# A change to a kernel

A Trainium2 kernel in Tile for eight cores. Each change is traced through the code before it is run; then its result is given, and at the end why.

## The inputs

From the reference program:

~~~python
D_MODEL = 1024
BATCH = 1
SEQ = 256
DEPTH = 2
N_A = DEPTH // 2
N_B = DEPTH - N_A
N_HEADS = 8
HEAD_DIM = D_MODEL // (2 * N_HEADS)
V_DIM = 2 * HEAD_DIM
CONV_WIDTH = 3
N_GROUPS = 4
EXPERTS_PER_GROUP = 4
N_EXPERTS = N_GROUPS * EXPERTS_PER_GROUP
TOP_K = 2
D_EXPERT = D_MODEL // 2
Q_BLOCK = 128
EPS = 1e-6
NEG_INF = -1e30
kernel_name = "yoco_shortconv_diffattn_hmoe_adaln"
_drawn_inputs = setup_float32
def setup_float32(seed: int = 0) -> dict:
    key = jax.random.key(0)
    ks = iter(jax.random.split(key, 40))
    D = D_MODEL
    f32 = jnp.float32
    def nrm(shape, s):
        return jax.random.normal(next(ks), shape, f32) * s
    return {
        "x": nrm((BATCH, SEQ, D), 1.0),
        "c": nrm((BATCH, D), 1.0),
        "mod_w": nrm((DEPTH, D, 6 * D), 0.5 * D ** -0.5),
        "mod_b": nrm((DEPTH, 6 * D), 0.02),
        "norm_mix_g": 1.0 + nrm((DEPTH, D), 0.02),
        "norm_ffn_g": 1.0 + nrm((DEPTH, D), 0.02),
        "conv_in_w": nrm((N_A, D, 3 * D), D ** -0.5),
        "conv_w": nrm((N_A, CONV_WIDTH, D), CONV_WIDTH ** -0.5),
        "conv_b": nrm((N_A, D), 0.02),
        "conv_out_w": nrm((N_A, D, D), D ** -0.5),
        "kv_mod_w": nrm((D, 2 * D), 0.5 * D ** -0.5),
        "kv_mod_b": nrm((2 * D,), 0.02),
        "kv_norm_g": 1.0 + nrm((D,), 0.02),
        "kv_w": nrm((D, 2 * D), D ** -0.5),
        "q_w": nrm((N_B, D, D), D ** -0.5),
        "lam_q1": nrm((N_B, HEAD_DIM), 0.1),
        "lam_k1": nrm((N_B, HEAD_DIM), 0.1),
        "lam_q2": nrm((N_B, HEAD_DIM), 0.1),
        "lam_k2": nrm((N_B, HEAD_DIM), 0.1),
        "subln_g": 1.0 + nrm((N_B, V_DIM), 0.02),
        "o_w": nrm((N_B, D, D), D ** -0.5),
        "router_group_w": nrm((DEPTH, D, N_GROUPS), D ** -0.5),
        "router_group_b": nrm((DEPTH, N_GROUPS), 0.01),
        "router_exp_w": nrm((DEPTH, D, N_EXPERTS), D ** -0.5),
        "router_exp_b": nrm((DEPTH, N_EXPERTS), 0.01),
        "exp_w1": nrm((DEPTH, N_EXPERTS, D, D_EXPERT), D ** -0.5),
        "exp_w3": nrm((DEPTH, N_EXPERTS, D, D_EXPERT), D ** -0.5),
        "exp_w2": nrm((DEPTH, N_EXPERTS, D_EXPERT, D), D_EXPERT ** -0.5),
        "final_norm_g": 1.0 + nrm((D,), 0.02),
    }
def setup_float32(seed=0):
    import zlib
    import numpy as np
    out = dict(_drawn_inputs(seed))
    spreads = {}
    factors = {'norm_mix_g': 3.212,
     'norm_ffn_g': 3.769,
     'conv_b': 6.073,
     'kv_mod_b': 5.704,
     'kv_norm_g': 8.0,
     'lam_q1': 4.506,
     'lam_k1': 5.762,
     'lam_q2': 4.751,
     'lam_k2': 8.0,
     'subln_g': 7.807,
     'router_group_b': 6.49,
     'router_exp_b': 7.587,
     'final_norm_g': 2.743}
    for name, (base, spread) in spreads.items():
        noise = np.random.default_rng([zlib.crc32(name.encode()), seed]).standard_normal(out[name].shape)
        drawn = base * np.exp(spread * noise) if base else spread * noise
        out[name] = __import__('jax').numpy.asarray(drawn.astype(out[name].dtype))
    for name, factor in factors.items():
        out[name] = (out[name] * factor).astype(out[name].dtype)
    return out
def setup_inputs():
    return {k: jnp.asarray(v).astype(jnp.bfloat16) for k, v in setup_float32(0).items()}
~~~

## The kernel

This version passes the check below. Parts that the changes do not touch are left out, as marked.

~~~python
import math
from concourse import mybir
import concourse.bass as bass
ALL = ("core_a", "core_b", "hbm")
G = [list(range(8))]
BF = mybir.dt.bfloat16
F32 = mybir.dt.float32
F16 = mybir.dt.float16
ALU = mybir.AluOpType
AF = mybir.ActivationFunctionType
AX = mybir.AxisListType
EPS = 1e-6
LAMBDA_INIT = 0.8 - 0.6 * math.exp(-0.3)
CAP = 64
LIM = CAP
YS = 16.0
def input_shard_spec():
    return {
        "kv_mod_w": (None, ALL),
        "kv_mod_b": (ALL,),
        "conv_w": (None, None, ALL),
        "conv_b": (None, ALL),
        "conv_out_w": (None, None, ALL),
        "q_w": (None, None, ALL),
        "o_w": (None, None, ALL),
        "router_group_w": (None, ALL, None),
        "router_exp_w": (None, ALL, None),
    }
def kernel(tc, ins, outs):
    nc = tc.nc
    V, S, P, T = nc.vector, nc.scalar, nc.gpsimd, nc.tensor
    import contextlib
    with contextlib.ExitStack() as st:
        wp = st.enter_context(tc.sbuf_pool(name="wp", bufs=1))
        sb = st.enter_context(tc.sbuf_pool(name="sb", bufs=1))
        ps = st.enter_context(tc.psum_pool(name="ps", bufs=1))
        st.enter_context(tc.manual_schedule())
        def sbt(shape, dt, name, tag=None):
            return sb.tile(shape, dt, name=name, tag=tag or name)
        def p1(shape, dt=F32):
            return ps.tile(shape, dt, name="b1", tag="b1", bufs=8)
        x_sb = wp.tile([128, 2, 1024], BF, name="x_sb")
        c_sb = wp.tile([128, 8], BF, name="c_sb")
        parA = wp.tile([36, 128], BF, name="parA")
        parB = wp.tile([17, 128], BF, name="parB")
        mbr = wp.tile([1, 1792], BF, name="mbr")
        lam4 = wp.tile([4, 64], BF, name="lam4")
        modwa = [wp.tile([128, 8, 256], BF, name=f"modwa{l}", tag="modwa") for l in range(2)]
        modwb = [wp.tile([128, 8, 512], BF, name=f"modwb{l}", tag="modwb") for l in range(2)]
        kvmw = wp.tile([128, 8, 256], BF, name="kvmw")
        ciw = wp.tile([128, 8, 3, 128], BF, name="ciw")
        cow = wp.tile([128, 8, 128], BF, name="cow")
        w1 = [[wp.tile([128, 8, 512], BF, name=f"w1_{l}{e}") for e in range(2)] for l in range(2)]
        w3 = [[wp.tile([128, 8, 512], BF, name=f"w3_{l}{e}") for e in range(2)] for l in range(2)]
        w2 = [[wp.tile([128, 4, 1024], BF, name=f"w2_{l}{e}") for e in range(2)] for l in range(2)]
        qw = wp.tile([128, 8, 128], BF, name="qw")
        kvw = wp.tile([128, 8, 2, 128], BF, name="kvw")
        ow = wp.tile([128, 8, 128], BF, name="ow")
# ... lines 59 to 66 left out
        pid = nc.partition_id()
        LAG = 3
        bulk = []
        gate = [None]
        def dep(ins_, on):
            tc.add_manual_dep(ins_.ins, on.ins.name, mybir.DependencyInfo(mybir.DependencyClass.Sync, mybir.DependencyReason.DATA), reason="load order")
        def load(out, in_):
            d = nc.sync.dma_start(out=out, in_=in_)
            if len(bulk) >= LAG:
                dep(d, bulk[-LAG])
            if gate[0] is not None:
                dep(d, gate[0])
                gate[0] = None
            bulk.append(d)
        def small(out, in_):
            nc.sync.dma_start(out=out, in_=in_)
        def rows(ap):
            return ap.rearrange("(k p) n -> p k n", p=128)
        def expert(n, l, e):
            return ins[n][l, bass.ds(e, 1)].rearrange("o k n -> (o k) n")
        def load_moda(l):
            load(modwa[l][:], ins["mod_w"][l, :, bass.ds(pid * 256, 256)].rearrange("(p k) n -> p k n", p=128))
        def load_modb(l):
            m = ins["mod_w"][l, :, bass.ds(pid * 512 + 2048, 512)].rearrange("(p k) n -> p k n", p=128)
            for h in range(2):
                load(modwb[l][:, h * 4 : (h + 1) * 4, :], m[:, h * 4 : (h + 1) * 4, :])
        def load_ciw(i, k0=0, k1=8):
            load(ciw[:, k0:k1, i, :], rows(ins["conv_in_w"][0, :, bass.ds(pid * 128 + 1024 * i, 128)])[:, k0:k1, :])
        def load_cow(k0, k1):
            load(cow[:, k0:k1, :], rows(ins["conv_out_w"][0])[:, k0:k1, :])
        def load_kv(i):
            load(kvw[:, :, i, :], rows(ins["kv_w"][:, bass.ds(pid * 128 + 1024 * i, 128)]))
        def load_up(l, e, pieces=range(4)):
            for i in pieces:
                t, n, h = ((w1, "exp_w1"), (w3, "exp_w3"))[i // 2] + (i % 2,)
                load(t[l][e][:, h * 4 : (h + 1) * 4, :], rows(expert(n, l, pid * 2 + e))[:, h * 4 : (h + 1) * 4, :])
        def load_up_rows(l, e, i, k0, k1):
            t, n = ((w1, "exp_w1"), (w3, "exp_w3"))[i]
            load(t[l][e][:, k0:k1, :], rows(expert(n, l, pid * 2 + e))[:, k0:k1, :])
        def load_down(l, e, pieces=range(2)):
            for h in pieces:
                load(w2[l][e][:, h * 2 : (h + 1) * 2, :], rows(expert("exp_w2", l, pid * 2 + e))[:, h * 2 : (h + 1) * 2, :])
        def behind(ins_):
            gate[0] = ins_
        load_moda(0)
        load_ciw(1)
        load_ciw(2, 0, 4)
        S.dma_start(out=mbr[:, 0:256], in_=ins["mod_b"][0:1, bass.ds(pid * 256, 256)])
        S.dma_start(out=parA[0:16, :], in_=ins["norm_mix_g"].rearrange("l (j p) -> (l j) p", p=128))
        R_NM, R_CW, R_CB, R_NF = 0, 16, 19, 20
        ones_f = sbt([128, 128], F32, "ones_f")
        V.memset(ones_f[:], 1.0)
        ones_b = sbt([128, 128], BF, "ones_b")
# ... lines 120 to 137 left out
        salls = []
# ... lines 139 to 157 left out
        rw = wp.tile([128, 2, 20], BF, name="rw")
        rb = wp.tile([128, 2, 20], BF, name="rb")
        id_b = sbt([128, 128], BF, "id_b")
# ... lines 161 to 172 left out
        S.dma_start(out=mbr[:, 256:768], in_=ins["mod_b"][0:1, bass.ds(pid * 512 + 2048, 512)])
# ... lines 174 to 180 left out
        V.scalar_tensor_tensor(xsq[:, 1, :], x_sb[:, 1, :], 1.0, x_sb[:, 1, :], op0=ALU.mult, op1=ALU.mult, accum_out=xss[:, 1:2])
        def gemv(out, parts):
            tiles = [(w, b0, j) for w, b0, n in parts for j in range(n)]
            for i, (w, b0, j) in enumerate(tiles):
                T.matmul(out[:, i, :], mbr[:, b0 + j * 128 : b0 + (j + 1) * 128], one2[:], start=i == 0, stop=False)
            for h in range(2):
                for i, (w, b0, j) in enumerate(tiles):
                    for k in range(4 * h, 4 * h + 4):
                        T.matmul(out[:, i, :], w[:, k, j * 128 : (j + 1) * 128], cact[:, k, :], start=False, stop=k == 7 and i == len(tiles) - 1)
        def gather(pairs, inside=None):
            with tc.collective(replica_groups=G, shared_outs=[o for o, _ in pairs], sems=len(pairs)) as cc:
                if inside:
                    inside()
                for (o, i), sem in zip(pairs, cc.sems):
                    inc = cc.remote_dma_broadcast_einops(o, i, remote_sem=sem, repeat="R p f -> S p R f")
                    assert inc == 16
                for (o, i), sem in zip(pairs, cc.sems):
                    cc.wait_inc(sem, 16, acquire=[o])
        def warm(n):
            if not n:
                return
            wt = p1([128, 128])
            for _ in range(n):
                T.matmul(wt[:], ones_b[:], ones_b[:], start=True, stop=True)
# ... lines 205 to 249 left out
        for k in range(8):
            if k in (2, 6):
                S.activation(h0[:, k, :], xnT[:, k, :], AF.Identity, bias=b0[:, k : k + 1], scale=a0[:, k : k + 1])
            else:
                (P if k in (3, 7) else V).tensor_scalar(h0[:, k, :], xnT[:, k, :], a0[:, k : k + 1], b0[:, k : k + 1], op0=ALU.mult, op1=ALU.add)
        cwd = sbt([128, 3, 128], F16, "cwd")
        for w in range(3):
            V.tensor_scalar(cwd[:, w, :], id_h[:], fm[:, R_CW + w : R_CW + w + 1], None, op0=ALU.mult)
        cbs = sbt([128, 1], F32, "cbs")
        V.tensor_scalar(cbs[:], fm[:, R_CB : R_CB + 1], 1.0 / YS, None, op0=ALU.mult)
        L1 = {}
        def late_params():
            ptb = p1([128, 17], BF)
            T.transpose(ptb[:], parB[:], id_b[0:17, 0:17])
            fmB = sbt([128, 17], F32, "fmB")
            V.tensor_copy(fmB[:], ptb[:])
            V.tensor_copy(gown[:, 2:3], fmB[:, bass.ds(pid + 9, 1)])
            gsub = sbt([128, 1], F32, "gsub")
            V.tensor_scalar(gsub[:], fmB[:, 8:9], 1.0 - LAMBDA_INIT, None, op0=ALU.mult)
            lp4 = p1([64, 4], BF)
            T.transpose(lp4[:], lam4[:], id_b[0:4, 0:4])
            lt4 = sbt([64, 4], F32, "lt4")
            V.tensor_copy(lt4[:], lp4[:])
            lt = sbt([64, 2], F32, "lt")
            V.tensor_mul(lt[:], lt4[:, 0:2], lt4[:, 2:4])
            lsp = p1([128, 2])
            T.matmul(lsp[:], ones_f[0:64, :], lt[:], start=True, stop=True)
            le = sbt([128, 2], F32, "le")
            S.activation(le[:], lsp[:], AF.Exp)
            neglam = sbt([128, 1], F32, "neglam")
            V.scalar_tensor_tensor(neglam[:], le[:, 1:2], -LAMBDA_INIT, le[:, 0:1], op0=ALU.add, op1=ALU.subtract)
            L1.update(gsub=gsub, fmB=fmB, neglam=neglam)
        up = [p1([128, 256]) for _ in range(3)]
        korder = range(8)
        for i in (1, 2, 0):
            for k in korder:
                T.matmul(up[i][:], ciw[:, k, i, :], h0[:, k, :], start=k == 0, stop=k == 7)
        cg = sbt([128, 256], F32, "cg")
        S.activation(cg[:], up[1][:], AF.Copy, scale=1.0 / YS)
        V.tensor_mul(z[:, 2:258], up[2][:], cg[:])
        bg = sbt([128, 256], F32, "bg", tag="zc")
# ... lines 291 to 324 left out
        xT = sbt([128, 256], F32, "xT0", tag="x3T")
# ... lines 326 to 331 left out
        def own_columns(l, mb):
            own = sbt([128, 4], F32, f"own{l}")
            mc = sbt([128, 4, 8], F32, f"mc{l}")
            V.tensor_copy(mc[:].rearrange("p v k -> p (v k)").rearrange("p (r j) -> p r j", j=4), mb)
            V.tensor_copy(own[:], mc[:, :, bass.ds(pid, 1)].rearrange("p v o -> p (v o)"))
            L1[f"mc{l}"] = mc
            return own
        def ffn_params(l, own):
            arow = sbt([128, 1], F32, f"arow{l}")
            V.scalar_tensor_tensor(arow[:], own[:, 2:3], 1.0, gown[:, l : l + 1], op0=ALU.add, op1=ALU.mult)
            rws = sbt([128, 20], F32, f"rws{l}")
            V.tensor_scalar(rws[:], rw[:, l, :], arow[:], None, op0=ALU.mult)
            return arow, rws
        def ffn_shift(l, own):
            mc = L1[f"mc{l}"]
            def early():
                rf = rfs[l]
                cp = p1([128, 20])
                T.matmul(cp[:], own[:, 1:2].broadcast_to([128, 128]), rf[:], start=True, stop=True)
                lsb = sbt([128, 62], F32, f"lsb{l}")
                V.tensor_copy(lsb[:, 42:62], cp[:])
                return lsb
            def late(evac):
                bhl = sbt([128, 2, 8], BF, f"bhl{l}")
                V.tensor_copy(bhl[:, 0, :], mc[:, 1, :])
                V.tensor_sub(bhl[:, 1, :], mc[:, 1, :], bhl[:, 0, :])
                bp = p1([16, 128], BF)
                T.transpose(bp[:], bhl[:].rearrange("p a k -> p (a k)"), id_b[:])
                bT = sbt([16, 128], BF, f"bT{l}")
                evac()
                V.tensor_copy(bT[:], bp[:])
                return bT
            return early, late
        def project(allx, w):
            pp = p1([128, 256])
            for k in range(8):
                T.matmul(pp[:], w[:, k, :], allx[:, k, 0:256], start=k == 0, stop=k == 7)
            return pp
        def residual(pp, gate_ap, xold, name):
            xnew = sbt([128, 256], F32, name)
            V.scalar_tensor_tensor(xnew[:], pp[:], gate_ap, xold[:], op0=ALU.mult, op1=ALU.add)
            return xnew
        def overflow(l, xT, own, xall, pos, rstd, cwb):
            wu = w1[l][0], w3[l][0]
            wd = w2[l][0]
            pr = sbt([128, 2], F32, f"ov_pr{l}", tag="ov_pr")
            cwe = sbt([128, 2], F32, f"ov_cw{l}", tag="ov_cw")
            so = sbt([128, 2, CAP], F16, f"ov_so{l}", tag="ov_so")
            sx = sbt([128, 2, CAP], BF, f"ov_sx{l}", tag="ov_sx")
            tok = sbt([CAP, 8, 128], F16, f"ov_tok{l}", tag="m_hg")
            ho = sbt([128, 8, CAP], BF, f"ov_ho{l}", tag="zc")
            tho = sbt([CAP, 512], F32, f"ov_th{l}", tag="m_th")
            go = sbt([CAP, 512], F32, f"ov_go{l}", tag="m_gg")
            hido = sbt([CAP, 512], BF, f"ov_hid{l}", tag="cg")
            hidt = sbt([128, 4, CAP], BF, f"ov_hidt{l}", tag="m_sq")
            yo = sbt([CAP, 128], BF, f"ov_yo{l}", tag="ov_yo")
            sco = sbt([CAP, 256], BF, f"ov_sc{l}", tag="m_xa")
            shift = L1[f"mc{l}"][:, 1, :].unsqueeze(2).broadcast_to([128, 8, CAP])
            with tc.For_i(0, 16, 1) as e:
                for t_, n in ((wu[0], "exp_w1"), (wu[1], "exp_w3")):
                    nc.sync.dma_start(out=t_[:], in_=rows(expert(n, l, e)))
                nc.sync.dma_start(out=wd[:, :, 0:128], in_=rows(expert("exp_w2", l, e)[:, bass.ds(pid * 128, 128)]))
                V.tensor_scalar(pr[:], pos[:, :, bass.ds(e, 1)].rearrange("p t o -> p (t o)"), float(-LIM), None, op0=ALU.add)
                V.tensor_mul(cwe[:], cwb[:, :, bass.ds(e, 1)].rearrange("p t o -> p (t o)"), rstd[:])
                with tc.For_i(0, (256 - LIM + CAP - 1) // CAP, 1):
                    for t in range(2):
                        V.tensor_scalar(so[:, t, :], iota_b[:], pr[:, t : t + 1], rstd[:, t : t + 1], op0=ALU.is_equal, op1=ALU.mult)
                        V.tensor_scalar(sx[:, t, :], iota_b[:], pr[:, t : t + 1], cwe[:, t : t + 1], op0=ALU.is_equal, op1=ALU.mult)
                    V.tensor_scalar(pr[:], pr[:], float(-CAP), None, op0=ALU.add)
                    for q in range(2):
                        tkp = p1([CAP, 4, 128])
                        for t in range(2):
                            T.matmul(tkp[:], so[:, t, :], xall[:, 4 * q : 4 * q + 4, t * 128 : (t + 1) * 128], start=t == 0, stop=t == 1)
                        V.tensor_copy(tok[:, 4 * q : 4 * q + 4, :], tkp[:])
                    hpo = p1([128, 8, CAP], F16)
                    for k in range(8):
                        T.transpose(hpo[:, k, :], tok[:, k, :], id_h[0:CAP, 0:CAP])
                    V.tensor_tensor(ho[:], hpo[:], shift, op=ALU.add)
                    hpair = []
                    for w in wu:
                        h_ = p1([CAP, 512])
                        for k in range(8):
                            T.matmul(h_[:], ho[:, k, :], w[:, k, :], start=k == 0, stop=k == 7)
                        hpair.append(h_)
                    S.activation(tho[:], hpair[0][:], AF.Tanh, scale=0.5)
                    V.scalar_tensor_tensor(go[:], tho[:], 1.0, hpair[0][:], op0=ALU.add, op1=ALU.mult)
                    V.tensor_mul(hido[:], go[:], hpair[1][:])
                    htp = p1([128, 4, CAP], BF)
                    for j in range(4):
                        T.transpose(htp[:, j, :], hido[:, j * 128 : (j + 1) * 128], id_b[0:CAP, 0:CAP])
                    V.tensor_copy(hidt[:], htp[:])
                    yo_ = p1([CAP, 128])
                    for j in range(4):
                        T.matmul(yo_[:], hidt[:, j, :], wd[:, j, 0:128], start=j == 0, stop=j == 3)
                    V.tensor_copy(yo[:], yo_[:])
                    tpo = p1([CAP, 256], BF)
                    for t in range(2):
                        T.transpose(tpo[:, t * 128 : (t + 1) * 128], sx[:, t, :], id_b[:])
                    V.tensor_copy(sco[:], tpo[:])
                    opo = p1([128, 256])
                    T.matmul(opo[:], yo[:], sco[:], start=True, stop=True)
                    V.scalar_tensor_tensor(xT[:], opo[:], own[:, 3:4], xT[:], op0=ALU.mult, op1=ALU.add)
        def moe(l, xT, fp, x_loads, y_loads, pool_loads, after_a2a):
            own, arow, rws, shift_early, shift_late = fp
            sq = sbt([128, 256], BF, f"sq{l}", tag="m_sq")
            S.activation(sq[:], xT[:], AF.Square, scale=1.0 / 32)
            xa = sbt([128, 256], BF, f"xa{l}", tag="m_xa")
            V.tensor_scalar(xa[:], xT[:], arow[:], None, op0=ALU.mult)
            lsb = shift_early()
            lp = p1([128, 42])
            T.matmul(lp[:, 0:20], xT[:, 0:128], rws[:], start=True, stop=True)
            T.matmul(lp[:, 21:41], xT[:, 128:256], rws[:], start=True, stop=True)
            for t in range(2):
# ... lines 445 to 537 left out
            def build_sw(t):
                V.tensor_tensor(
                    sw[:, t],
                    iota_b[:].unsqueeze(1).broadcast_to([128, 16, CAP]),
                    pos[:, t, :].unsqueeze(2).broadcast_to([128, 16, CAP]),
                    op=ALU.is_equal,
                )
# ... lines 545 to 548 left out
            def up_mm(e, w):
                h_ = p1([128, 4, CAP])
                for j in range(4):
                    for k in range(8):
                        T.matmul(h_[:, j, :], w[:, k, j * 128 : (j + 1) * 128], hg[:, k, e * CAP : (e + 1) * CAP], start=k == 0, stop=k == 7)
                return h_
            def hidden(e):
                th = sbt([128, 4, CAP], F32, f"th{l}{e}", tag="m_th")
                S.activation(th[:], hh[e, 0][:], AF.Tanh, scale=0.5)
                gg = sbt([128, 4, CAP], F32, f"gg{l}{e}", tag="m_gg")
                V.scalar_tensor_tensor(gg[:], th[:], 1.0, hh[e, 0][:], op0=ALU.add, op1=ALU.mult)
                hid = sbt([128, 4, CAP], BF, f"hid{l}{e}", tag=f"m_hid{e}")
                V.tensor_mul(hid[:], gg[:], hh[e, 1][:])
                hids[e] = hid
            def combine_matrices():
                for h in range(4):
                    tp = p1([128, 2, 256], BF)
                    for r in range(2):
                        for t in range(2):
                            e = 2 * (h * 2 + r)
                            T.transpose(tp[:, r, t * 128 : (t + 1) * 128], sw[:, t, e : e + 2, :].rearrange("p e c -> p (e c)"), id_b[:])
                    (V.tensor_copy if h % 2 else S.copy)(sc[:, h * 2 : (h + 1) * 2, :], tp[:])
            def combine_weights():
                cwo = sbt([128, 2, 2], BF, f"cwo{l}", tag="m_cwo")
                V.tensor_copy(cwo[:], cwb[:, :, bass.ds(pid * 2, 2)])
                wsp = p1([128, 1])
                for e in range(2):
                    for t in range(2):
                        T.matmul(wsp[e * CAP : (e + 1) * CAP, :], sel[:, t, e, :], cwo[:, t, e : e + 1], start=t == 0, stop=t == 1)
                V.tensor_copy(ws[:], wsp[:])
            ws = sbt([128, 1], F32, f"ws{l}", tag="m_ws")
            yp = []
            def down_mm(e, js):
                if not yp:
                    yp.extend(p1([128, 256]) for _ in range(4))
                for n in range(4):
                    for j in js:
                        T.matmul(yp[n][e * CAP : (e + 1) * CAP, :], hids[e][:, j, :], w2[l][e][:, j, n * 256 : (n + 1) * 256], start=j == 0, stop=j == 3)
            hh[0, 0] = up_mm(0, w1[l][0])
            build_sw(0)
            hh[0, 1] = up_mm(0, w3[l][0])
            hidden(0)
            hh[1, 0] = up_mm(1, w1[l][1])
            build_sw(1)
            if l == 0:
                combine_weights()
                down_mm(0, range(4))
                hh[1, 1] = up_mm(1, w3[l][1])
                hidden(1)
                combine_matrices()
            else:
                hh[1, 1] = up_mm(1, w3[l][1])
                hidden(1)
                combine_weights()
                combine_matrices()
                down_mm(0, range(4))
            down_mm(1, (0, 1))
            down_mm(1, (2, 3))
            for n in range(4):
                dst = ys[:, 2 * n : 2 * n + 2, :].rearrange("p r f -> p (r f)")
                if n % 2:
                    i_ys = V.tensor_scalar(dst, yp[n][:], ws[:], None, op0=ALU.mult)
                else:
                    S.activation(dst, yp[n][:], AF.Copy, scale=ws[:])
            yr = sbt([128, 8, 128], BF, f"yr{l}", tag="m_yr")
            with tc.collective(replica_groups=G, shared_outs=[yr[:]], sems=1) as cc:
                inc = cc.remote_dma_broadcast_einops(yr[:], ys[:], remote_sem=cc.sems[0], rearrange="R P S F -> S P R F")
                cc.wait_inc(cc.sems[0], inc, acquire=[yr[:]])
            behind(i_ys)
            y_loads()
            n_most = nc.values_load(most[127:128, 0:1], min_val=0, max_val=256)
            with tc.If(n_most > LIM):
                overflow(l, xT, own, xall, pos, rstd, cwb)
            after_a2a()
            op_ = p1([128, 256])
            for r in range(8):
                T.matmul(op_[:], yr[:, r, :], sc[:, r, :], start=r == 0, stop=r == 7)
            xnew = sbt([128, 256], F32, f"xmoe{l}", tag="m_xmoe")
            V.scalar_tensor_tensor(xnew[:], op_[:], own[:, 3:4], xT[:], op0=ALU.mult, op1=ALU.add)
            return xnew
        rfs = []
        for l in range(2):
# ... lines 631 to 633 left out
        def ffn_inputs(l, mb, allx, w, gscale, xold, name):
            own = own_columns(l, mb)
            pp = project(allx, w)
            g = own[:, 0:1]
            if gscale != 1.0:
                gs = sbt([128, 1], F32, f"gs{l}")
                V.tensor_scalar(gs[:], g, gscale, None, op0=ALU.mult)
                g = gs[:]
            arow, rws = ffn_params(l, own)
            shift_early, shift_late = ffn_shift(l, own)
            return residual(pp, g, xold, name), (own, arow, rws, shift_early, shift_late)
        xT, fp0 = ffn_inputs(0, m0ball[:], ya, cow, YS, xT, "x1T")
        x2f = sbt([128, 132], F32, "x2f")
        x2b = x2f[:].bitcast(BF)
        x2af = sbt([128, 8, 132], F32, "x2af", tag="g1")
        x2all = x2af[:].bitcast(BF)
        def layer1_gemv(i):
            mp1 = p1([128, 2, 2])
            gemv(mp1, [((modwa[1], 768, 2), (kvmw, 1536, 2))[i]])
            V.tensor_reduce(x2f[:, 128 + 2 * i : 130 + 2 * i], mp1[:], axis=AX.X, op=ALU.add)
        def loads_x1():
            load_up(0, 0, [2, 3])
            load_down(0, 0)
            load_up(0, 1)
            load_down(0, 1)
            load_moda(1)
            load(kvmw[:], ins["kv_mod_w"].rearrange("(p k) n -> p k n", p=128))
        def loads_y1():
            load(qw[:], rows(ins["q_w"][0]))
            load_kv(0)
        def pool_loads0():
            P.dma_start(out=parB[0:8, :], in_=ins["kv_norm_g"].rearrange("(j p) -> j p", p=128))
            P.dma_start(out=parB[8:9, :], in_=ins["subln_g"][:, :])
            P.dma_start(out=parB[9:17, :], in_=ins["final_norm_g"].rearrange("(j p) -> j p", p=128))
            for i, n in enumerate(("lam_q1", "lam_q2", "lam_k1", "lam_k2")):
                P.dma_start(out=lam4[i : i + 1, :], in_=ins[n][:, :])
            P.dma_start(out=mbr[:, 768:1024], in_=ins["mod_b"][1:2, bass.ds(pid * 256, 256)])
            P.dma_start(out=mbr[:, 1024:1536], in_=ins["mod_b"][1:2, bass.ds(pid * 512 + 2048, 512)])
            P.dma_start(out=mbr[:, 1536:1792], in_=ins["kv_mod_b"].rearrange("(o n) -> o n", o=1))
        def after_y0():
            layer1_gemv(0)
            warm(24)
        xT = moe(0, xT, fp0, loads_x1, loads_y1, pool_loads0, after_y0)
        def ssq_partial(xT, tag):
            sq = sbt([128, 256], BF, f"sq{tag}", tag="m_sq")
            S.activation(sq[:], xT[:], AF.Square, scale=1.0 / 32)
            sp = p1([128, 2])
            for t in range(2):
                T.matmul(sp[:, t : t + 1], sq[:, t * 128 : (t + 1) * 128], ones_b[:, 0:1], start=True, stop=True)
            s_ = sbt([128, 2], F32, f"ssp{tag}")
            V.tensor_copy(s_[:], sp[:])
            return s_
        def rstd_of(sall, tag):
            s_ = sbt([128, 2], F32, f"ssum{tag}")
            V.tensor_reduce(s_[:], sall[:].rearrange("p r f -> p f r"), axis=AX.X, op=ALU.add)
            r_ = sbt([128, 2], F32, f"rstd{tag}")
            P.tensor_tensor(r_[:], s_[:], mhalf[:], op=ALU.pow)
            return r_
        i_x2 = V.tensor_copy(x2b[:, 0:256], xT[:])
        layer1_gemv(1)
        ss2 = ssq_partial(xT, "a")
        gather([(x2af[:], x2f[:]), (salls[0][:, 0:8, :], ss2[:])])
        behind(i_x2)
        late_params()
        warm(22)
        load_kv(1)
        load_modb(1)
        load(ow[:], rows(ins["o_w"][0]))
        load_up(1, 0, [0, 1, 2])
        m1 = x2af[:, :, 128:132]
        m1c = sbt([128, 4, 8], F32, "m1c")
        V.tensor_copy(m1c[:, 0:2, :].rearrange("p v k -> p (v k)").rearrange("p (r j) -> p r j", j=2), m1[:, :, 0:2])
        V.tensor_copy(m1c[:, 2:4, :].rearrange("p v k -> p (v k)").rearrange("p (r j) -> p r j", j=2), m1[:, :, 2:4])
        aq = sbt([128, 8], F32, "aq")
        V.scalar_tensor_tensor(aq[:], m1c[:, 1, :], 1.0, fm[:, R_NM + 8 : R_NM + 16], op0=ALU.add, op1=ALU.mult)
        akv = sbt([128, 8], F32, "akv")
        V.scalar_tensor_tensor(akv[:], m1c[:, 3, :], 1.0, L1["fmB"][:, 0:8], op0=ALU.add, op1=ALU.mult)
        qws = sbt([128, 8, 128], BF, "qws")
        kvws = sbt([128, 8, 2, 128], BF, "kvws", tag="g5")
        def scale_v(out, w, a, k):
            V.tensor_scalar(out, w, a[:, k : k + 1], None, op0=ALU.mult)
        def scale_s(out, w, a, k):
            S.activation(out, w, AF.Copy, scale=a[:, k : k + 1])
        for k in range(8):
            scale_v(qws[:, k, :], qw[:, k, :], aq, k)
            if k == 1:
                rs2 = rstd_of(salls[0], "a")
        for k in range(6):
            scale_s(kvws[:, k, 0, :], kvw[:, k, 0, :], akv, k)
        sh = sbt([128, 2, 8], BF, "sh")
        V.tensor_copy(sh[:, 0, :], m1c[:, 0, :])
        V.tensor_copy(sh[:, 1, :], m1c[:, 2, :])
        rs2h = sbt([128, 2], F16, "rs2h")
        V.tensor_copy(rs2h[:], rs2[:])
        for k in range(6, 8):
            scale_v(kvws[:, k, 0, :], kvw[:, k, 0, :], akv, k)
        for k in range(4):
            scale_v(kvws[:, k, 1, :], kvw[:, k, 1, :], akv, k)
        neglam = L1["neglam"]
        qkp = []
        for i, w in enumerate((qws[:, :, :], kvws[:, :, 0, :])):
            qp = p1([128, 256])
            for k in range(8):
                T.matmul(qp[:], w[:, k, :], x2all[:, k, 0:256], start=k == 0, stop=k == 7)
            qkp.append(qp)
            if i == 0:
                rbp = p1([128, 256])
                for t in range(2):
                    T.matmul(rbp[:, t * 128 : (t + 1) * 128], rs2h[:, t : t + 1].broadcast_to([128, 128]), id_h[:], start=True, stop=True)
                bp = p1([128, 1])
                for k in range(8):
                    T.matmul(bp[:], qw[:, k, :], sh[:, 0, k : k + 1], start=k == 0, stop=k == 7)
                bq = sbt([128, 1], F32, "bq")
                V.tensor_scalar(bq[:], bp[:], 0.125, None, op0=ALU.mult)
        rbb = sbt([128, 256], F32, "rbb")
        S.copy(rbb[:], rbp[:])
        for k in range(4, 8):
            scale_s(kvws[:, k, 1, :], kvw[:, k, 1, :], akv, k)
        q0 = sbt([128, 256], F32, "q0", tag="m_gg")
        V.tensor_mul(q0[:], qkp[0][:], rbb[:])
        qT = sbt([128, 256], BF, "qT")
        S.activation(qT[:], q0[:], AF.Identity, bias=bq[:], scale=0.125)
        kT = sbt([128, 256], BF, "kT")
        V.tensor_mul(kT[:], qkp[1][:], rbb[:])
        vp = p1([128, 2, 128])
        for t in range(2):
            for k in range(8):
                T.matmul(vp[:, t, :], x2all[:, k, t * 128 : (t + 1) * 128], kvws[:, k, 1, :], start=k == 0, stop=k == 7)
        bvp = p1([128, 128])
        for k in range(8):
            T.matmul(bvp[:], sh[:, 1, k : k + 1].broadcast_to([128, 128]), kvw[:, k, 1, :], start=k == 0, stop=k == 7)
        bv = sbt([128, 128], F32, "bv")
        sp = {}
        for qt in (1, 0):
            n = 128 * (qt + 1)
            for i in range(2):
                sp[qt, i] = p1([128, n])
                T.matmul(sp[qt, i][:], id_b[:], alibi[qt][:], start=True, stop=False)
        for qt in (1, 0):
            n = 128 * (qt + 1)
            for i in range(2):
                T.matmul(sp[qt, i][:], qT[64 * i : 64 * i + 64, qt * 128 : (qt + 1) * 128], kT[64 * i : 64 * i + 64, 0:n], start=False, stop=True)
        oTf = sbt([128, 132], F32, "oTf")
        oT = oTf[:].bitcast(BF)
        mp1b = p1([128, 4, 2])
        gemv(mp1b, [(modwb[1], 1024, 4)])
        S.copy(bv[:], bvp[:])
        warm(30)
        nm, ex, sm = {}, {}, {}
        for qt in (1, 0):
# ... lines 784 to 791 left out
        def make_v(t):
            V.scalar_tensor_tensor(vv[:, t, :], vp[:, t, :], rs2[:, t : t + 1], bv[:], op0=ALU.mult, op1=ALU.add)
# ... lines 794 to 800 left out
        def e2_of(qt):
            V.tensor_scalar(e2[qt][:], ex[qt][:, 1, :], rc[qt][:, 1:2], neglam[:], op0=ALU.mult, op1=ALU.mult)
        def aa_of(qt):
            V.scalar_tensor_tensor(aas[qt][:], ex[qt][:, 0, :], rc[qt][:, 0:1], e2[qt][:], op0=ALU.mult, op1=ALU.add)
# ... lines 805 to 834 left out
        on = sbt([128, 2, 128], BF, "on")
# ... lines 836 to 840 left out
        i_o = V.tensor_scalar(oT[:, 0:256], otp[:], L1["gsub"][:], None, op0=ALU.mult)
# ... lines 842 to 848 left out
        m1b = oaf[:, :, 128:132]
        xT, fp1 = ffn_inputs(1, m1b, oall, ow, 1.0, xT, "x3T")
        def loads_x3():
            load_down(1, 0)
            load_up(1, 1, [1, 2, 3])
            load_down(1, 1)
        xT = moe(1, xT, fp1, loads_x3, lambda: None, lambda: None, lambda: warm(19))
        xg = sbt([128, 256], BF, "xg")
        V.tensor_scalar(xg[:], xT[:], gown[:, 2:3], None, op0=ALU.mult)
        xgp = p1([128, 256], BF)
        for t in range(2):
            T.transpose(xgp[:, t * 128 : (t + 1) * 128], xg[:, t * 128 : (t + 1) * 128], id_b[:])
        xgb = sbt([128, 256], BF, "xgb")
        V.tensor_copy(xgb[:], xgp[:])
# ... lines 863 to 872 left out
~~~

## The check

Each version is built for the chip and then run in the instruction-level simulator with its race detector on. The run must end, and the outputs must be finite and agree with the reference within bounds. A version can fail by a data race, a semaphore race, a deadlock, NaN or inf, wrong values, a read of memory that it has not written, or a refusal by the build. The simulator fills memory that was never written with NaN and refuses most reads of bytes that still belong to an earlier tile. Tile gives a tile its slot at its first write; tiles of one tag take their slots in the order in which the code first writes them, while other ready work may be reordered; a deadlock over slots is found when the kernel is built.

## Change 1, to the kernel above

~~~diff
--- before.py
+++ after.py
@@ -106,6 +106,8 @@
         def load_down(l, e, pieces=range(2)):
             for h in pieces:
                 load(w2[l][e][:, h * 2 : (h + 1) * 2, :], rows(expert("exp_w2", l, pid * 2 + e))[:, h * 2 : (h + 1) * 2, :])
+        def load_down_cols(l, e, c0, c1):
+            load(w2[l][e][:, :, c0:c1], rows(expert("exp_w2", l, pid * 2 + e))[:, :, c0:c1])
         def behind(ins_):
             gate[0] = ins_
         load_moda(0)
@@ -258,27 +260,29 @@
         cbs = sbt([128, 1], F32, "cbs")
         V.tensor_scalar(cbs[:], fm[:, R_CB : R_CB + 1], 1.0 / YS, None, op0=ALU.mult)
         L1 = {}
-        def late_params():
+        def late_params_a():
             ptb = p1([128, 17], BF)
             T.transpose(ptb[:], parB[:], id_b[0:17, 0:17])
+            lp4 = p1([64, 4], BF)
+            T.transpose(lp4[:], lam4[:], id_b[0:4, 0:4])
             fmB = sbt([128, 17], F32, "fmB")
             V.tensor_copy(fmB[:], ptb[:])
             V.tensor_copy(gown[:, 2:3], fmB[:, bass.ds(pid + 9, 1)])
             gsub = sbt([128, 1], F32, "gsub")
             V.tensor_scalar(gsub[:], fmB[:, 8:9], 1.0 - LAMBDA_INIT, None, op0=ALU.mult)
-            lp4 = p1([64, 4], BF)
-            T.transpose(lp4[:], lam4[:], id_b[0:4, 0:4])
             lt4 = sbt([64, 4], F32, "lt4")
             V.tensor_copy(lt4[:], lp4[:])
             lt = sbt([64, 2], F32, "lt")
             V.tensor_mul(lt[:], lt4[:, 0:2], lt4[:, 2:4])
+            L1.update(gsub=gsub, fmB=fmB, lt=lt)
+        def late_params_b():
             lsp = p1([128, 2])
-            T.matmul(lsp[:], ones_f[0:64, :], lt[:], start=True, stop=True)
+            T.matmul(lsp[:], ones_f[0:64, :], L1["lt"][:], start=True, stop=True)
             le = sbt([128, 2], F32, "le")
             S.activation(le[:], lsp[:], AF.Exp)
             neglam = sbt([128, 1], F32, "neglam")
             V.scalar_tensor_tensor(neglam[:], le[:, 1:2], -LAMBDA_INIT, le[:, 0:1], op0=ALU.add, op1=ALU.subtract)
-            L1.update(gsub=gsub, fmB=fmB, neglam=neglam)
+            L1.update(neglam=neglam)
         up = [p1([128, 256]) for _ in range(3)]
         korder = range(8)
         for i in (1, 2, 0):
@@ -431,7 +435,7 @@
                     opo = p1([128, 256])
                     T.matmul(opo[:], yo[:], sco[:], start=True, stop=True)
                     V.scalar_tensor_tensor(xT[:], opo[:], own[:, 3:4], xT[:], op0=ALU.mult, op1=ALU.add)
-        def moe(l, xT, fp, x_loads, y_loads, pool_loads, after_a2a):
+        def moe(l, xT, fp, x_loads, y_loads, pool_loads, after_a2a, ride=None):
             own, arow, rws, shift_early, shift_late = fp
             sq = sbt([128, 256], BF, f"sq{l}", tag="m_sq")
             S.activation(sq[:], xT[:], AF.Square, scale=1.0 / 32)
@@ -578,12 +582,22 @@
                 V.tensor_copy(ws[:], wsp[:])
             ws = sbt([128, 1], F32, f"ws{l}", tag="m_ws")
             yp = []
-            def down_mm(e, js):
-                if not yp:
-                    yp.extend(p1([128, 256]) for _ in range(4))
+            def down_mm(e, n):
+                for j in range(4):
+                    T.matmul(yp[n][e * CAP : (e + 1) * CAP, :], hids[e][:, j, :], w2[l][e][:, j, n * 256 : (n + 1) * 256], start=j == 0, stop=j == 3)
+            def down0():
+                yp.extend(p1([128, 256]) for _ in range(4))
                 for n in range(4):
-                    for j in js:
-                        T.matmul(yp[n][e * CAP : (e + 1) * CAP, :], hids[e][:, j, :], w2[l][e][:, j, n * 256 : (n + 1) * 256], start=j == 0, stop=j == 3)
+                    down_mm(0, n)
+            def scale_y(eng, n, c0, c1):
+                dst = ys[:, 2 * n : 2 * n + 2, :].rearrange("p r f -> p (r f)")[:, c0:c1]
+                if eng is V:
+                    return V.tensor_scalar(dst, yp[n][:, c0:c1], ws[:], None, op0=ALU.mult)
+                return S.activation(dst, yp[n][:, c0:c1], AF.Copy, scale=ws[:])
+            def check_overflow():
+                n_most = nc.values_load(most[127:128, 0:1], min_val=0, max_val=256)
+                with tc.If(n_most > LIM):
+                    overflow(l, xT, own, xall, pos, rstd, cwb)
             hh[0, 0] = up_mm(0, w1[l][0])
             build_sw(0)
             hh[0, 1] = up_mm(0, w3[l][0])
@@ -592,7 +606,7 @@
             build_sw(1)
             if l == 0:
                 combine_weights()
-                down_mm(0, range(4))
+                down0()
                 hh[1, 1] = up_mm(1, w3[l][1])
                 hidden(1)
                 combine_matrices()
@@ -601,24 +615,28 @@
                 hidden(1)
                 combine_weights()
                 combine_matrices()
-                down_mm(0, range(4))
-            down_mm(1, (0, 1))
-            down_mm(1, (2, 3))
+                down0()
+            if l == 0:
+                check_overflow()
             for n in range(4):
-                dst = ys[:, 2 * n : 2 * n + 2, :].rearrange("p r f -> p (r f)")
-                if n % 2:
-                    i_ys = V.tensor_scalar(dst, yp[n][:], ws[:], None, op0=ALU.mult)
-                else:
-                    S.activation(dst, yp[n][:], AF.Copy, scale=ws[:])
+                down_mm(1, n)
+                if n < 3:
+                    scale_y(V if n % 2 else S, n, 0, 256)
+            scale_y(S, 3, 0, 128)
+            i_ys = scale_y(V, 3, 128, 256)
             yr = sbt([128, 8, 128], BF, f"yr{l}", tag="m_yr")
-            with tc.collective(replica_groups=G, shared_outs=[yr[:]], sems=1) as cc:
+            ride_out = ride[0] if ride else []
+            with tc.collective(replica_groups=G, shared_outs=[yr[:]] + ride_out, sems=1 + len(ride_out)) as cc:
                 inc = cc.remote_dma_broadcast_einops(yr[:], ys[:], remote_sem=cc.sems[0], rearrange="R P S F -> S P R F")
+                behind(i_ys)
+                y_loads()
+                if ride:
+                    cc.remote_dma_broadcast_einops(ride_out[0], ride[1](), remote_sem=cc.sems[1], repeat="R p f -> S p R f")
                 cc.wait_inc(cc.sems[0], inc, acquire=[yr[:]])
-            behind(i_ys)
-            y_loads()
-            n_most = nc.values_load(most[127:128, 0:1], min_val=0, max_val=256)
-            with tc.If(n_most > LIM):
-                overflow(l, xT, own, xall, pos, rstd, cwb)
+                if ride:
+                    cc.wait_inc(cc.sems[1], 16, acquire=ride_out)
+            if l == 1:
+                check_overflow()
             after_a2a()
             op_ = p1([128, 256])
             for r in range(8):
@@ -643,24 +661,30 @@
             shift_early, shift_late = ffn_shift(l, own)
             return residual(pp, g, xold, name), (own, arow, rws, shift_early, shift_late)
         xT, fp0 = ffn_inputs(0, m0ball[:], ya, cow, YS, xT, "x1T")
-        x2f = sbt([128, 132], F32, "x2f")
-        x2b = x2f[:].bitcast(BF)
-        x2af = sbt([128, 8, 132], F32, "x2af", tag="g1")
-        x2all = x2af[:].bitcast(BF)
-        def layer1_gemv(i):
-            mp1 = p1([128, 2, 2])
-            gemv(mp1, [((modwa[1], 768, 2), (kvmw, 1536, 2))[i]])
-            V.tensor_reduce(x2f[:, 128 + 2 * i : 130 + 2 * i], mp1[:], axis=AX.X, op=ALU.add)
+        x2b = sbt([128, 256], BF, "x2b")
+        x2all = sbt([128, 8, 256], BF, "x2all", tag="g1")
+        m1s = sbt([128, 4], F32, "m1s")
+        m1 = sbt([128, 8, 4], F32, "m1")
+        def layer1_gemv():
+            for i in range(2):
+                mp1 = p1([128, 2, 2])
+                gemv(mp1, [((modwa[1], 768, 2), (kvmw, 1536, 2))[i]])
+                i_m1 = V.tensor_reduce(m1s[:, 2 * i : 2 * i + 2], mp1[:], axis=AX.X, op=ALU.add)
+                warm((8, 4)[i])
+            behind(i_m1)
+            load_kv(0)
+            return m1s[:]
         def loads_x1():
             load_up(0, 0, [2, 3])
             load_down(0, 0)
             load_up(0, 1)
-            load_down(0, 1)
+            load_down_cols(0, 1, 0, 512)
+            load_down_cols(0, 1, 512, 768)
+            load_down_cols(0, 1, 768, 1024)
             load_moda(1)
             load(kvmw[:], ins["kv_mod_w"].rearrange("(p k) n -> p k n", p=128))
         def loads_y1():
             load(qw[:], rows(ins["q_w"][0]))
-            load_kv(0)
         def pool_loads0():
             P.dma_start(out=parB[0:8, :], in_=ins["kv_norm_g"].rearrange("(j p) -> j p", p=128))
             P.dma_start(out=parB[8:9, :], in_=ins["subln_g"][:, :])
@@ -671,9 +695,8 @@
             P.dma_start(out=mbr[:, 1024:1536], in_=ins["mod_b"][1:2, bass.ds(pid * 512 + 2048, 512)])
             P.dma_start(out=mbr[:, 1536:1792], in_=ins["kv_mod_b"].rearrange("(o n) -> o n", o=1))
         def after_y0():
-            layer1_gemv(0)
-            warm(24)
-        xT = moe(0, xT, fp0, loads_x1, loads_y1, pool_loads0, after_y0)
+            late_params_a()
+        xT = moe(0, xT, fp0, loads_x1, loads_y1, pool_loads0, after_y0, ([m1[:]], layer1_gemv))
         def ssq_partial(xT, tag):
             sq = sbt([128, 256], BF, f"sq{tag}", tag="m_sq")
             S.activation(sq[:], xT[:], AF.Square, scale=1.0 / 32)
@@ -689,18 +712,16 @@
             r_ = sbt([128, 2], F32, f"rstd{tag}")
             P.tensor_tensor(r_[:], s_[:], mhalf[:], op=ALU.pow)
             return r_
-        i_x2 = V.tensor_copy(x2b[:, 0:256], xT[:])
-        layer1_gemv(1)
+        i_x2 = V.tensor_copy(x2b[:], xT[:])
         ss2 = ssq_partial(xT, "a")
-        gather([(x2af[:], x2f[:]), (salls[0][:, 0:8, :], ss2[:])])
+        gather([(x2all[:], x2b[:]), (salls[0][:, 0:8, :], ss2[:])])
         behind(i_x2)
-        late_params()
-        warm(22)
+        late_params_b()
+        warm(24)
         load_kv(1)
         load_modb(1)
         load(ow[:], rows(ins["o_w"][0]))
         load_up(1, 0, [0, 1, 2])
-        m1 = x2af[:, :, 128:132]
         m1c = sbt([128, 4, 8], F32, "m1c")
         V.tensor_copy(m1c[:, 0:2, :].rearrange("p v k -> p (v k)").rearrange("p (r j) -> p r j", j=2), m1[:, :, 0:2])
         V.tensor_copy(m1c[:, 2:4, :].rearrange("p v k -> p (v k)").rearrange("p (r j) -> p r j", j=2), m1[:, :, 2:4])
@@ -716,19 +737,16 @@
             S.activation(out, w, AF.Copy, scale=a[:, k : k + 1])
         for k in range(8):
             scale_v(qws[:, k, :], qw[:, k, :], aq, k)
-            if k == 1:
-                rs2 = rstd_of(salls[0], "a")
         for k in range(6):
             scale_s(kvws[:, k, 0, :], kvw[:, k, 0, :], akv, k)
         sh = sbt([128, 2, 8], BF, "sh")
         V.tensor_copy(sh[:, 0, :], m1c[:, 0, :])
         V.tensor_copy(sh[:, 1, :], m1c[:, 2, :])
+        for k in range(6, 8):
+            scale_v(kvws[:, k, 0, :], kvw[:, k, 0, :], akv, k)
+        rs2 = rstd_of(salls[0], "a")
         rs2h = sbt([128, 2], F16, "rs2h")
         V.tensor_copy(rs2h[:], rs2[:])
-        for k in range(6, 8):
-            scale_v(kvws[:, k, 0, :], kvw[:, k, 0, :], akv, k)
-        for k in range(4):
-            scale_v(kvws[:, k, 1, :], kvw[:, k, 1, :], akv, k)
         neglam = L1["neglam"]
         qkp = []
         for i, w in enumerate((qws[:, :, :], kvws[:, :, 0, :])):
@@ -747,32 +765,35 @@
                 V.tensor_scalar(bq[:], bp[:], 0.125, None, op0=ALU.mult)
         rbb = sbt([128, 256], F32, "rbb")
         S.copy(rbb[:], rbp[:])
-        for k in range(4, 8):
-            scale_s(kvws[:, k, 1, :], kvw[:, k, 1, :], akv, k)
         q0 = sbt([128, 256], F32, "q0", tag="m_gg")
         V.tensor_mul(q0[:], qkp[0][:], rbb[:])
         qT = sbt([128, 256], BF, "qT")
         S.activation(qT[:], q0[:], AF.Identity, bias=bq[:], scale=0.125)
         kT = sbt([128, 256], BF, "kT")
         V.tensor_mul(kT[:], qkp[1][:], rbb[:])
-        vp = p1([128, 2, 128])
-        for t in range(2):
-            for k in range(8):
-                T.matmul(vp[:, t, :], x2all[:, k, t * 128 : (t + 1) * 128], kvws[:, k, 1, :], start=k == 0, stop=k == 7)
-        bvp = p1([128, 128])
         for k in range(8):
-            T.matmul(bvp[:], sh[:, 1, k : k + 1].broadcast_to([128, 128]), kvw[:, k, 1, :], start=k == 0, stop=k == 7)
-        bv = sbt([128, 128], F32, "bv")
+            (scale_v if k < 5 else scale_s)(kvws[:, k, 1, :], kvw[:, k, 1, :], akv, k)
         sp = {}
         for qt in (1, 0):
             n = 128 * (qt + 1)
             for i in range(2):
                 sp[qt, i] = p1([128, n])
                 T.matmul(sp[qt, i][:], id_b[:], alibi[qt][:], start=True, stop=False)
+        vp = p1([128, 2, 128])
+        def value_mm(t):
+            for k in range(8):
+                T.matmul(vp[:, t, :], x2all[:, k, t * 128 : (t + 1) * 128], kvws[:, k, 1, :], start=k == 0, stop=k == 7)
+        warm(2)
         for qt in (1, 0):
             n = 128 * (qt + 1)
             for i in range(2):
                 T.matmul(sp[qt, i][:], qT[64 * i : 64 * i + 64, qt * 128 : (qt + 1) * 128], kT[64 * i : 64 * i + 64, 0:n], start=False, stop=True)
+        value_mm(0)
+        value_mm(1)
+        bvp = p1([128, 128])
+        for k in range(8):
+            T.matmul(bvp[:], sh[:, 1, k : k + 1].broadcast_to([128, 128]), kvw[:, k, 1, :], start=k == 0, stop=k == 7)
+        bv = sbt([128, 128], F32, "bv")
         oTf = sbt([128, 132], F32, "oTf")
         oT = oTf[:].bitcast(BF)
         mp1b = p1([128, 4, 2])
@@ -851,7 +872,8 @@
         def loads_x3():
             load_down(1, 0)
             load_up(1, 1, [1, 2, 3])
-            load_down(1, 1)
+            load_down_cols(1, 1, 0, 512)
+            load_down_cols(1, 1, 512, 1024)
         xT = moe(1, xT, fp1, loads_x3, lambda: None, lambda: None, lambda: warm(19))
         xg = sbt([128, 256], BF, "xg")
         V.tensor_scalar(xg[:], xT[:], gown[:, 2:3], None, op0=ALU.mult)
~~~

### Trace

1. The diff, hunk by hunk.
   - `load_down_cols`: a loader for a column range of `w2[l][e]`.
   - `late_params` becomes `_a` (transposes, `fmB`, `gsub`, `lt`) and `_b` (`lsp`, `le`, `neglam`).
   - `moe` gains `ride`.
   - `down_mm` works by `n`; `down0`, `scale_y` and `check_overflow` are new; `yp[3]` is scaled half by S, half by V.
   - `check_overflow` runs before `down_mm(1, n)` for l=0 and after the collective for l=1.
   - The y collective may carry a second output, semaphore and gemv.
   - `x2f`/`x2af` become `x2b` [128,256], `x2all` [128,8,256] (tag `g1`), `m1s` [128,4] and `m1` [128,8,4].
   - Loads are recut; `load_kv(0)` moves; `late_params_a` goes into `after_y0`.
   - `rs2`, the `kvws` value scaling, `vp` and `bvp` move later; `warm(2)` is added.

2. Do the column loads cover `w2`? For l=0: 0:512, 512:768, 768:1024, with all four j rows in each. `down_mm(1, n)` reads `n * 256 : (n + 1) * 256`: n=0 and 1 take the first load, n=2 the second, n=3 the third. For l=1 the cuts are 0:512 and 512:1024. Every column is written once before its read. The extra entries in `bulk` only move which load `bulk[-LAG]` names, always an earlier one on the same list, so no cycle arises.

3. Does the early overflow in layer 0 destroy anything still needed? It reloads `w1[0][0]`, `w3[0][0]` and columns 0:128 of `w2[0][0]`. Their readers `up_mm(0, ...)` and `down0()` are all coded above `check_overflow()`. `down_mm(1, n)` reads `w2[l][1]` and `hids[1]`, the latter under tag `m_hid1`, which `overflow` does not name. It does take `m_hg`, `m_th`, `m_gg`, `cg`, `zc`, `m_sq` and `m_xa`. `hg` is last read by `up_mm(1, w3[l][1])`, and `th`, `gg` by `hidden(1)`, both earlier. The declaration of `ys` is left out; the scalings that write it come after the overflow in code order. `xT` is updated in place and only read later by `xnew`. Nothing is lost.

4. Can the overflow run out of PSUM slots, with `yp` now live across it? Eight banks, of which `yp[0..3]` hold four. `hh[1,0]` and `hh[1,1]` are consumed by `hidden(1)`, `wsp` by its copy, each `tp` by its copy to `sc`. Four remain. In the body, `tkp` q=0 is copied, then q=1; `hpo` is copied to `ho`; `hpair` needs two; `htp`, `yo_`, `tpo` and `opo` are each copied or consumed in turn. At most about three are live at once, on the first trip as on the last. Four are enough.

5. Does any accumulation straddle the branch? `down0` finishes groups with `stop=j == 3` on partitions 0–63, quadrants 0 and 1. `down_mm(1, n)` starts at partition 64, quadrants 2 and 3. The Trainium skill's PSUM page says a starting matmul clears bits only over the bank's written quadrants, so the first half stays. `yp[n]` is complete when `scale_y` follows `down_mm(1, n)`.

6. Can S and V meet in one bank at `yp[3]`? `scale_y(S, 3, 0, 128)` and `scale_y(V, 3, 128, 256)` read disjoint columns of one bank, and the skill's PSUM page warns that even read against read collides. Both are ordinary tracked instructions on one tile, not in a critical section, and Tile serializes two engines on one bank of a tensor. Their outputs in `ys` are disjoint. For n=0..2, the next matmuls write a different bank from the one being read.

7. The collective. For l=0 `shared_outs=[yr[:], m1[:]]`, `sems=2`. The y broadcast uses `cc.sems[0]`; the ride uses `cc.sems[1]` with the same `repeat` form that `gather` asserts gives 16. Each is waited for on its own semaphore, 16 for the ride, with `acquire=ride_out`. Increments cannot mix. For l=1 `ride_out` is empty and `sems=1`.

8. Who writes `m1s` before it is sent? `ride[1]()` runs `layer1_gemv` first: i=0 reduces into columns 0:2, i=1 into 2:4. All four are written, then returned. The sources are `modwa[1]`, `kvmw` and `mbr[:, 768:1024]`, `[1536:1792]`. The first two come from `loads_x1`, the third from `pool_loads0`; their call sites lie in left-out lines. `m1` is read after the collective, at `m1c`, with [128,8,2] slices matching the "(r j)" view.

9. Could the loads inside the collective close a cycle? `behind(i_ys)` gates `qw`, then `behind(i_m1)` gates `load_kv(0)`. `i_m1` needs `kvmw`, queued before `qw`; `i_ys` is before the collective. Peers need nothing from these loads. `load_kv(1)` is gated on `i_x2`, after the gather. No edge runs backwards.

10. Late parameters. `late_params_a` runs in `after_y0`; `parB`, `lam4` come from `pool_loads0`. `L1["lt"]` is set there, before `late_params_b` reads it; `fmB` precedes `akv`; `neglam` precedes its read. `ptb` and `lp4` take two banks, freed by the V copies. `gown[:, 2:3]` is read only at the end.

11. The new x2 tiles. `x2all[:, k, 0:256]` spans the whole bf16 row; the gather pair `x2all`/`x2b` has 256 elements on both sides. `g1`'s request falls from 4224 to 4096 bytes; `x2b`, `m1s` and `m1` need 656 where `x2f` needed 528. Growth is at most about 128 bytes.

12. Attention banks. First writes run: four `sp`, the `warm(2)` tile, `vp`, `bvp`, `mp1b`, the `warm(30)` tile. `qkp`, `rbp` and `bp` are released by `q0`, `rbb`, `kT`, `bq`, none of which needs a later bank. At `warm(30)` the live ones are 4 + vp + bvp + mp1b + wt = 8, the first warm tile being unread and free; `bvp` is released by `S.copy(bv...)` without help from later tiles. That `vp` is named before `warm(2)` does not matter, since its slot comes at `value_mm(0)`. The `sp` groups stay open over other banks only.

13. Values. `kvws[:, k, 1, :]` is scaled for k=0..4 on V and 5..7 on S, all eight before `value_mm`. In `vp`, t=0 finishes at k=7 before t=1 clears bits; its data remain. `rs2` precedes `rs2h` and `make_v`.

14. Weighing. No fault follows from the printed lines. The riskiest new access is the layer-0 overflow amid live `yp` and expert-1 state; it is closed by its use of expert-0 buffers only, after `down0()`, with four banks free. The shared bank of `yp[3]` is closed by Tile's ordering. The forecast is a pass.

Verdict before the run: it passes the check (chance of passing: 80 in 100).

### Result

The version deadlocked.

~~~text
concourse.bass_interp.DeadlockException: Deadlock detected!
Tile b1_997 (needed by I-950, BassTileConditionalBlock from kernel.py::599) is waiting for a slot of tag 'b1' (without tag= or offset=, a tile's tag is its name) of pool 'ps' (bufs=8); only 4 of that tag's slots are held (by b1_853, b1_854, b1_855, b1_856), but this control-flow block can't start until as many are free as its body uses.
If the tiles on a line above must be live at the same time, raise bufs= for their tag or give some of them another tag.
Core 0, ins I-1055, InstMatmult from kernel.py::587 deadlocked waiting for instruction I-950, BassTileConditionalBlock from kernel.py::599 to start in instruction I-1055
Core 0, ins I-1056, InstMatmult from kernel.py::587 deadlocked waiting for instruction I-1055, InstMatmult from kernel.py::587 to start in instruction I-1056
Core 0, ins I-1057, InstMatmult from kernel.py::587 deadlocked waiting for instruction I-1056, InstMatmult from kernel.py::587 to start in instruction I-1057
Core 0, ins I-1059, InstActivation from kernel.py::596 deadlocked waiting for instruction I-1058, InstMatmult from kernel.py::587 to complete in instruction I-1059
Core 0, ins I-1059, InstActivation from kernel.py::596 deadlocked waiting for instruction I-950, BassTileConditionalBlock from kernel.py::599 to start in instruction I-1059
Core 0, ins I-1063, InstMatmult from kernel.py::587 deadlocked waiting for instruction I-1062, 
~~~

## Why change 1 failed

Another version passed the same check. Against the failing version:

~~~diff
--- before.py
+++ after.py
@@ -390,6 +390,10 @@
             hidt = sbt([128, 4, CAP], BF, f"ov_hidt{l}", tag="m_sq")
             yo = sbt([CAP, 128], BF, f"ov_yo{l}", tag="ov_yo")
             sco = sbt([CAP, 256], BF, f"ov_sc{l}", tag="m_xa")
+            pb = [p1([128, 512]) for _ in range(4)]
+            hpo = pb[2][:].bitcast(F16)[:, 0:512].rearrange("p (k c) -> p k c", k=8)
+            htp = pb[2][:].bitcast(BF)[:, 0:256].rearrange("p (j c) -> p j c", j=4)
+            tpo = pb[3][0:CAP, :].bitcast(BF)[:, 0:256]
             shift = L1[f"mc{l}"][:, 1, :].unsqueeze(2).broadcast_to([128, 8, CAP])
             with tc.For_i(0, 16, 1) as e:
                 for t_, n in ((wu[0], "exp_w1"), (wu[1], "exp_w3")):
@@ -403,38 +407,35 @@
                         V.tensor_scalar(sx[:, t, :], iota_b[:], pr[:, t : t + 1], cwe[:, t : t + 1], op0=ALU.is_equal, op1=ALU.mult)
                     V.tensor_scalar(pr[:], pr[:], float(-CAP), None, op0=ALU.add)
                     for q in range(2):
-                        tkp = p1([CAP, 4, 128])
+                        tkp = pb[q][0:CAP, :].rearrange("p (k f) -> p k f", k=4)
                         for t in range(2):
-                            T.matmul(tkp[:], so[:, t, :], xall[:, 4 * q : 4 * q + 4, t * 128 : (t + 1) * 128], start=t == 0, stop=t == 1)
-                        V.tensor_copy(tok[:, 4 * q : 4 * q + 4, :], tkp[:])
-                    hpo = p1([128, 8, CAP], F16)
+                            T.matmul(tkp, so[:, t, :], xall[:, 4 * q : 4 * q + 4, t * 128 : (t + 1) * 128], start=t == 0, stop=t == 1)
+                        V.tensor_copy(tok[:, 4 * q : 4 * q + 4, :], tkp)
                     for k in range(8):
                         T.transpose(hpo[:, k, :], tok[:, k, :], id_h[0:CAP, 0:CAP])
-                    V.tensor_tensor(ho[:], hpo[:], shift, op=ALU.add)
+                    V.tensor_tensor(ho[:], hpo, shift, op=ALU.add)
                     hpair = []
-                    for w in wu:
-                        h_ = p1([CAP, 512])
+                    for i, w in enumerate(wu):
+                        h_ = pb[i][0:CAP, :]
                         for k in range(8):
-                            T.matmul(h_[:], ho[:, k, :], w[:, k, :], start=k == 0, stop=k == 7)
+                            T.matmul(h_, ho[:, k, :], w[:, k, :], start=k == 0, stop=k == 7)
                         hpair.append(h_)
-                    S.activation(tho[:], hpair[0][:], AF.Tanh, scale=0.5)
-                    V.scalar_tensor_tensor(go[:], tho[:], 1.0, hpair[0][:], op0=ALU.add, op1=ALU.mult)
-                    V.tensor_mul(hido[:], go[:], hpair[1][:])
-                    htp = p1([128, 4, CAP], BF)
+                    S.activation(tho[:], hpair[0], AF.Tanh, scale=0.5)
+                    V.scalar_tensor_tensor(go[:], tho[:], 1.0, hpair[0], op0=ALU.add, op1=ALU.mult)
+                    V.tensor_mul(hido[:], go[:], hpair[1])
                     for j in range(4):
                         T.transpose(htp[:, j, :], hido[:, j * 128 : (j + 1) * 128], id_b[0:CAP, 0:CAP])
-                    V.tensor_copy(hidt[:], htp[:])
-                    yo_ = p1([CAP, 128])
+                    V.tensor_copy(hidt[:], htp)
+                    yo_ = pb[3][0:CAP, 0:128]
                     for j in range(4):
-                        T.matmul(yo_[:], hidt[:, j, :], wd[:, j, 0:128], start=j == 0, stop=j == 3)
-                    V.tensor_copy(yo[:], yo_[:])
-                    tpo = p1([CAP, 256], BF)
+                        T.matmul(yo_, hidt[:, j, :], wd[:, j, 0:128], start=j == 0, stop=j == 3)
+                    V.tensor_copy(yo[:], yo_)
                     for t in range(2):
                         T.transpose(tpo[:, t * 128 : (t + 1) * 128], sx[:, t, :], id_b[:])
-                    V.tensor_copy(sco[:], tpo[:])
-                    opo = p1([128, 256])
-                    T.matmul(opo[:], yo[:], sco[:], start=True, stop=True)
-                    V.scalar_tensor_tensor(xT[:], opo[:], own[:, 3:4], xT[:], op0=ALU.mult, op1=ALU.add)
+                    V.tensor_copy(sco[:], tpo)
+                    opo = pb[2][:, 0:256]
+                    T.matmul(opo, yo[:], sco[:], start=True, stop=True)
+                    V.scalar_tensor_tensor(xT[:], opo, own[:, 3:4], xT[:], op0=ALU.mult, op1=ALU.add)
         def moe(l, xT, fp, x_loads, y_loads, pool_loads, after_a2a, ride=None):
             own, arow, rws, shift_early, shift_late = fp
             sq = sbt([128, 256], BF, f"sq{l}", tag="m_sq")
~~~

The rule comes from the message: a control-flow block "can't start until as many are free as its body uses". Recycling of slots inside the body did not bring its demand down to the four that were free.

In layer 0 the change puts `check_overflow()` after `down0()` and before `down_mm(1, n)`. `yp.extend(p1([128, 256]) for _ in range(4))` then holds four of the eight `b1` slots (`b1_853` to `b1_856`). They are released only after the `scale_y` reads, which are coded after the block.

The body of `overflow` makes nine `p1` tiles over its code: `tkp` twice, `hpo`, `h_` twice, `htp`, `yo_`, `tpo`, `opo`. The message does not print the demand. It exceeds the four free, and it is at most eight, since the same body passed before the change with `bufs=8`. Block I-950 therefore waits for `yp`, while matmul I-1055 of `down_mm` waits for I-950 to start, and activation I-1059 of `scale_y` waits behind both. The cycle closes whatever `n_most` is, because it is found while ordering.

In the kernel before the change the branch came after all the `ys` scalings, so `yp` could be released first.

The repair's `pb = [p1([128, 512]) for _ in range(4)]` and the views `pb[q]`, `pb[i]`, `pb[2]`, `pb[3]` cut the body to four tiles beside the four of `yp`. That is a cure: the demand really falls to what is free.

On a chip. The build stops while the instructions are being ordered, so no program exists and nothing reaches a chip.

The trace in hindsight. Step 4 visited the right place and went wrong: "At most about three are live at once, on the first trip as on the last. Four are enough." It counted peak liveness, as if the body drew slots one by one like straight-line code. That a block may have to find its whole demand free before starting was never tested, although Tile schedules an `If` as a discrete unit.

The printed code showed the pieces: nine `p1` tiles in the body, `bufs=8`, four `yp` tiles held across the call, and the only readers of `yp`, in `scale_y`, coded after it. Step 5 followed `yp` across the branch but asked only about accumulation bits. Step 9 looked for a cycle among the loads only. Step 14 repeated "four banks free" as a ground for calling the overflow risk closed. The trace named no second fault. Its byte counts in step 11 and its bank count of eight in step 12 recount correctly.

To carry over. When an `If` block is moved to a point where tiles of a shared tag are still held and are released only by later code, compare the free slots with all the slots the block's body uses under that tag, not with its peak liveness.
